# A change to a kernel

A Trainium2 kernel in raw Bass. Each change is traced through the code before it is run; then its result is given, and at the end why.

## The inputs

From the reference program:

~~~python
D_MODEL = 2048
BATCH = 1
SEQ = 256
DEPTH = 2
N_A_LAYERS = DEPTH // 2
N_B_LAYERS = DEPTH - N_A_LAYERS
RMS_EPS = 1e-6
L2_EPS = 1e-6
NEG_INF = -1e30
FORCE_SCORE = 1e4
GDN_QK_HEADS = 16
GDN_V_HEADS = 32
GDN_HEAD_DIM = 128
GDN_QK_DIM = GDN_QK_HEADS * GDN_HEAD_DIM
GDN_V_DIM = GDN_V_HEADS * GDN_HEAD_DIM
GDN_CONV_DIM = 2 * GDN_QK_DIM + GDN_V_DIM
GDN_CONV = 4
GDN_CHUNK = 64
GDN_IN_DIM = GDN_CONV_DIM + GDN_V_DIM + 2 * GDN_V_HEADS
NSA_HEADS = 16
NSA_KV_GROUPS = 4
NSA_HEADS_PER_GROUP = NSA_HEADS // NSA_KV_GROUPS
NSA_HEAD_DIM = 128
NSA_Q_DIM = NSA_HEADS * NSA_HEAD_DIM
NSA_IN_DIM = NSA_Q_DIM + 3 * NSA_HEADS
NSA_KV_DIM = 6 * NSA_KV_GROUPS * NSA_HEAD_DIM
CMP_BLOCK = 32
CMP_STRIDE = 16
CMP_HIDDEN = 256
SEL_BLOCK = 64
SEL_COUNT = 16
WINDOW = 512
Q_BLOCK = 128
SEL_RATIO = SEL_BLOCK // CMP_STRIDE
SEL_OVERLAP_W = (1.0, 2.0, 2.0, 2.0, 1.0)
FFN_HIDDEN = -(-8 * D_MODEL // (3 * 256)) * 256
kernel_name = "yoco_gdn_nsa_hybrid"
~~~

The reference program's inputs, by name, type and shape:

~~~text
x: float32 [1, 256, 2048]
mixer_norm_g: float32 [2, 2048]
ffn_norm_g: float32 [2, 2048]
ffn_w_gate_up: float32 [2, 2048, 11264]
ffn_w_down: float32 [2, 5632, 2048]
gdn_w_in: float32 [1, 2048, 12352]
gdn_conv_w: float32 [1, 4, 8192]
gdn_a_log: float32 [1, 32]
gdn_dt_bias: float32 [1, 32]
gdn_out_norm_g: float32 [1, 128]
gdn_w_out: float32 [1, 4096, 2048]
kv_norm_g: float32 [2048]
kv_w: float32 [2048, 3072]
cmp_pos: float32 [32, 128]
cmp_w1_k: float32 [4096, 256]
cmp_w2_k: float32 [256, 128]
cmp_w1_v: float32 [4096, 256]
cmp_w2_v: float32 [256, 128]
nsa_w_in: float32 [1, 2048, 2096]
nsa_w_out: float32 [1, 2048, 2048]
final_norm_g: float32 [2048]
~~~

## The kernel

This version passes the check below. Parts that the changes do not touch are left out, as marked.

~~~python
import concourse.bass as bass
from concourse import mybir
from contextlib import ExitStack
P = 128
SEQ, DM = 256, 2048
NT = SEQ // P
KT = DM // P
COLS = 512
CHK = 4
CHUNK = CHK * COLS
PIECE = CHUNK // 2
WS = 4
HEADS = 32
GROUPS = 8
# ... lines 15 to 23 left out
C_GDN = 16 * GROUPS
# ... lines 25 to 36 left out
RAW_FREE = [FFN_AT[kind, j] for j in range(4) for kind in ("11", "21", "pa", "pb")] + [24 + n for n in range(8)]
MORE = 8 * (FBLK - 1)
RING = 6
O_FFN0 = 2 * B_FFN0
O_KV, O_CMP, O_ATT, O_FFN1 = [2 * b + MORE for b in (B_KV, B_CMP, B_ATT, B_FFN1)]
O_END = 2 * CHUNKS + 2 * MORE
def surplus(o):
    return MORE * ((o >= O_KV - 8) + (o >= O_END - 8))
K_ID, K_TRI, K_ONE = [P * i for i in range(3)]
K_EPS = 3 * P
K_NH = K_EPS + 1
K_EARLY = 3 * P + 16
K_CAP, K_STRT, K_M1, K_M1T, K_LV = [K_EARLY + P * i for i in range(5)]
K_I32 = K_LV + QUADS * 32
K_C1 = K_I32 + 32
K_D1 = K_C1 + 32
K_D0 = K_D1 + P
K_CD = K_D1 + 2 * P
K_CV = K_CD + NT * CB
K_SL = K_CV + NT * CB
K_END = K_SL + 16
A_CONV, A_GAIN = 0, GROUPS * 32
A_ALOG = A_GAIN + 5 * KT
A_DT = A_ALOG + HEADS
A_ONG = A_DT + HEADS
A_POS = A_ONG + 1
A_END = A_POS + CMPB
GW = 36
AW = 28
# ... lines 66 to 77 stand in the diff
            {16 + n + n // 2 * 2: ("z", n) for n in range(8)} | {18 + n + n // 2 * 2: ("out", n) for n in range(8)}
    slots, part, n = {}, None, 0
    for word in GDN_PIECES[it].split():
        if word.isdigit():
            slots[int(word)], n = (part, n), n + 1
        else:
            part, n = word.rstrip("0123456789"), int(word.lstrip("abcdefghijklmnopqrstuvwxyz") or 0)
# ... lines 85 to 91 stand in the diff
        for part, n in (slots[hs] for hs in sorted(slots)):
            if n == 0 or (part in ("out", "old") and n % 2 == 0):
                turn = 1 - turn
            accs[it, part, n] = turn
# ... lines 96 to 102 stand in the diff
    GDN_PAIR |= {f"y{_lv}": 0, f"t{_lv}": 1}
def gdn_table(which, text):
    return sorted([(int(hs), name, GDN_PAIR.get(name), which) for hs, *names in (line.split() for line in
                  text.strip().split("\n")) for name in names], key=lambda e: e[0])
SOLVE_STEPS = gdn_table(SOLVE, """
    0 y0
    1 t0
    2 u0 conv_v0a
    3 y1 conv_v0b
    4 t1
    5 u1 conv_v1a y2 strict conv_v1b
    7 silu_v t2 u2
    10 y3
    11 t3 u3
    13 y4
    14 t4
    15 u4 v_t2 y5
    16 t5 u5 nw
    18 ru
    19 v0
    20 s
    21 ks
    22 v1 fill
    23 o
    26 osum
# ... lines 128 to 149 stand in the diff
    7 dif
    9 qk_t conv_qk0a
    11 conv_qk0b conv_qk1a
    12 conv_qk1b
    16 silu_qk
    17 squares
    18 ss
    19 decay
    22 qkn
    23 v_t beta
    24 qk1
    25 kkqk
    28 k_t
    29 nr init masks""")
FIRST_STEPS = gdn_table(ONCE, """
    8 gates1
    10 gates1b
    13 gates2""") + gdn_table(PREP, """
    8 qk_t conv_qk0a conv_qk0b
    9 conv_qk1a
    11 conv_qk1b
    12 silu_qk
    14 squares
    17 ss fill factors qkn
    20 v_t dif k_t
    21 beta kkqk decay
    22 qk1 nr init
    23 masks""")
SOLVE_1 = gdn_table(SOLVE, """
    0 y0
    1 t0
    2 u0 conv_v0a
    3 y1 conv_v0b
    4 t1
    5 u1 conv_v1a y2 strict conv_v1b
    7 silu_v t2 u2
    10 y3
    11 t3 u3
# ... lines 188 to 192 left out
    19 v0
    21 s
    23 ks v1
    24 o fill osum
    27 oscale
    31 o_t""")
PREP_1 = gdn_table(PREP, """
    1 factors
    9 dif qk_t conv_qk0a
    11 conv_qk0b conv_qk1a
    13 conv_qk1b
    16 silu_qk
    17 squares decay
    18 ss
    21 qkn
    22 beta
    23 v_t
    25 qk1
    26 kkqk k_t
    28 nr init
    29 masks""")
SOLVE_7 = gdn_table(SOLVE, """
    0 y0
    1 t0
    2 u0 conv_v0a
    3 y1 conv_v0b
    4 t1
    5 u1 conv_v1a y2 strict conv_v1b
    7 silu_v t2 u2
    10 y3
    11 t3 u3
    13 y4
    14 t4
# ... lines 226 to 236 stand in the diff
    9 dif qk_t conv_qk0a
    11 conv_qk0b conv_qk1a
    15 conv_qk1b
    16 silu_qk squares
    18 decay ss
    21 qkn
    22 beta
    24 v_t qk1
    25 kkqk
    26 k_t nr init
    28 masks""")
# ... lines 248 to 254 stand in the diff
    return [(name, p, which) for h, name, p, which in table if h == hs]
def att_run(part, g, lo=0, hi=8):
    return [(part, g, n) for n in range(lo, hi)]
ATT_ORDER = [piece for part, g in (("q", 0), ("q", 1), ("q", 2), ("out", 0), ("q", 3), ("out", 1), ("out", 2), ("out", 3))
             for piece in att_run(part, g)]
ATT_COUNTS = (8, 12, 12, 12, 10, 10)
ATT_PIECES = [ATT_ORDER[sum(ATT_COUNTS[:it]):sum(ATT_COUNTS[:it + 1])] for it in range(len(ATT_COUNTS))]
ATT_BASE = [sum(len(p) for p in ATT_PIECES[:it]) for it in range(len(ATT_PIECES))]
ATT_PAIR = {"gates": 0, "gates_f": 0, "sc1a": 0, "sc0a": 1, "sc1b": 0, "sc0b": 1, "pt1a": 0, "pt0a": 1, "pva": 0,
            "ptc": 1, "pvc": 1, "pt1b": 0, "pt0b": 1, "pvb": 0, "o_t": 0, "q_t": 1}
def att_table(text):
    return [(int(at), name, ATT_PAIR.get(name)) for at, *names in (line.split() for line in text.strip().split("\n"))
            for name in names]
ATT_ONCE = att_table("""
    7 gates
    8 q_t gates_f""")
ATT_CHAIN_1 = att_table("""
    0 sc1a mx1a sc0a sc1b mx0a scc
    3 scs sc0b
    4 mx1b mx0b pt0a pt1a
    6 ptc
    7 pva
    8 pt1b pt0b
    9 pvc pvb
    12 o_t
    14 q_t""")
ATT_CHAIN_2 = att_table("""
    0 sc1a sc0a
# ... lines 283 to 311 left out
    15 q_t""")
ATT_CHAINS = {0: ATT_ONCE, 1: ATT_CHAIN_1, 2: ATT_CHAIN_2, 3: ATT_CHAIN_3, 4: ATT_CHAIN_4, KVG + 1: []}
def att_steps(it, at):
    return [(name, p, it if name == "q_t" or it == 0 else it - 1) for s, name, p in ATT_CHAINS[it]
            if s == at and not (name == "q_t" and it == KVG)]
class Phase:
    def __init__(self, start, lists, lo=0, hi=0, body=()):
        self.start, self.lo, self.hi = dict(start), lo, hi
        self.per = {k: sum(q == k for q, _ in body) for k in start}
        self.base, self.index = {}, {}
        n = dict(start)
        its = sorted([i for i in lists if i < lo]) + (["body"] if hi > lo else []) + sorted(i for i in lists if i >= hi)
        for i in its:
            self.base[i] = dict(n)
            seen = {k: 0 for k in n}
            self.index[i] = {}
            for pair, name in (body if i == "body" else lists[i]):
                self.index[i][name] = (pair, seen[pair])
                seen[pair] += 1
            times = hi - lo if i == "body" else 1
            n = {k: n[k] + times * seen[k] for k in n}
        self.end = n
    def before(self, name, it):
        key = it if isinstance(it, int) and it in self.base else "body"
        pair, at = self.index[key][name]
        value = self.base[key][pair] + at
        return value if key != "body" else (it - self.lo) * self.per[pair] + value
    def after(self, name, it):
# ... lines 340 to 346 stand in the diff
            uses.append((f"a{gdn_acc(it, part, n)}", f"{part}{n // 2}"))
        if part in ("qk", "v", "z") and n == 7:
            uses.append((f"a{gdn_acc(it, part, n)}", part))
        uses += [(f"x{p}", m) for m, p, _ in gdn_steps(key, hs) if p is not None]
    return uses
def ffn_uses(up, down):
    uses = [("a0", "gate"), ("a1", "up")] if up else []
    uses = [("a0", "m16"), ("a1", "m57")] if up and down else uses
    uses += [(f"a{k % 2}", f"down{k}") for k in range(4)] if down else []
    return uses + ([("x0", "hid_t")] if up else [])
def att_uses(it):
    uses, pieces = [], ATT_PIECES[it]
    for at in range(16):
        if at < len(pieces):
            part, g, n = pieces[at]
            if part == "q" and n == 7:
                uses.append((f"a{g % 2}", f"q{g}"))
            if part == "out" and n % 2:
                uses.append((f"a{n // 2 % 2}", f"out{g}{n // 2}"))
        uses += [(f"x{p}", f"{name}{g}") for name, p, g in att_steps(it, at) if p is not None]
    return uses
NORM_USES = [(f"x{r % 2}", f"norm{r}") for r in range(4)]
KV_TURNED = (0, 1, 2, 4)
KV_ORDER = ["k k k k", "k k k k", "k k c k c k c", "k c k k c k", "k c k c c k k", "k k k k"]
def kv_chunks():
    out, cmp_ = [], 0
    for s, kinds in enumerate(KV_ORDER):
        k = 0
        for kind in kinds.split():
            out.append(("kv", s, k) if kind == "k" else ("cmp", cmp_ // 4, cmp_ % 4))
            k, cmp_ = k + (kind == "k"), cmp_ + (kind == "c")
    return out
KV_CHUNKS = kv_chunks()
KV_AT = {chunk: i for i, chunk in enumerate(KV_CHUNKS)}
HID_AT, W2_AT = ("kv", 4, 3), ("kv", 5, 1)
BLOCKS0_HI, BLOCKS1_HI, HC_OUT = ("kv", 1, 2), ("kv", 3, 0), (("kv", 3, 1), ("kv", 4, 2))
BLOCKS_AT = ((("kv", 1, 1), ("kv", 1, 2), ("kv", 1, 3)), (("kv", 2, 2), ("kv", 2, 3), ("kv", 3, 0)))
# ... lines 384 to 390 stand in the diff
NORM2 = Phase(FFN0.end, {0: NORM_USES})
KV = Phase(NORM2.end, {0: KV_USES})
NORM3 = Phase(KV.end, {0: NORM_USES})
ATTN = Phase(NORM3.end, {it: att_uses(it) for it in range(KVG + 2)})
NORM4 = Phase(ATTN.end, {0: NORM_USES})
FFN1 = Phase(NORM4.end, {0: ffn_uses(True, False), 1: ffn_uses(True, True), FBLK - 1: ffn_uses(True, True),
                         FBLK: ffn_uses(False, True)}, 2, FBLK - 1, ffn_uses(True, True))
class Chain:
    def __init__(self, eng, semaphore):
        self.eng, self.sem, self.n, self.seen = eng, semaphore, 0, 0
    def link(self, instruction):
        instruction.then_inc(self.sem, 1)
        self.n, self.seen = self.n + 1, self.seen + 1
        self.eng.wait_ge(self.sem, self.n)
    def loop(self, lo, hi, per, body):
        base = self.n
        with self.eng.Fori(lo, hi) as it:
            self.n, self.seen = (it - lo) * per + base, 0
            body(it)
            assert self.seen == per, (self.seen, per)
        self.n = base + (hi - lo) * per
def build(nc, stream, consts, params, tails, w2, gfin, x, xt, out):
    f32, f32r = mybir.dt.float32, mybir.dt.float32r
    ALU, ACT, AX = mybir.AluOpType, mybir.ActivationFunctionType, mybir.AxisListType
    MUL, ADD, SUB = ALU.mult, ALU.add, ALU.subtract
    ds = bass.ds
    D_SC = float(P) ** -0.5
    ONE = dict(start=True, stop=True)
    ctx = ExitStack()
    rows_dram = nc.dram_tensor("gdn_rows", (GROUPS, 1024), f32, kind="Internal").ap()
# ... lines 421 to 426 left out
    with ctx:
        RAW = sb("RAW", [P, RAWS, PIECE])
        W_HI, W_LO = (sb(n, [P, WS, PIECE], f32r) for n in ("W_HI", "W_LO"))
        X_HI, X_LO = (sb(n, [P, KT * SEQ], f32r) for n in ("X_HI", "X_LO"))
        A_HI, A_LO, B_HI, B_LO = (sb(n, [P, CHK * SEQ], f32r) for n in ("A_HI", "A_LO", "B_HI", "B_LO"))
# ... lines 432 to 437 left out
        GA, GP, CW, SM = sb("GA", [P, GROUPS * GW]), sb("GP", [P, GW]), sb("CW", [P, 32]), sb("SM", [P, 24])
# ... lines 439 to 470 left out
        S, kd = w(2064 + 10240, 512), w(2064 + 10752, 512)
# ... lines 472 to 485 left out
        BLOCKS = [((TR, UR), (NR, YQ)), ((A_HI, A_LO), (B_HI, B_LO))]
# ... lines 487 to 494 left out
        hn = tiles2(w(8 * 1024, NT * DM))
        gfs = w(2 * 1024, DM)
        fin_junk, fin_parts = w(4 * 1024, NT * DM), SM[:, 8:16]
        (in_head, in_const, in_masks, sm_zero, x_first, tail_in, w2_in, fin_in, pad_zero, hi_ready, lo_ready, w_used, x_hi, sumsq, rstd, tail_hi, tail_lo,
         gate_abs, gate_exp, gate_ea, gate_ln, gate_g, gate_cum, gate_fac, rows_out, rows_in, conv_done, silu_done, sq_done, rb_done,
         qkn_done, qk1_done, cw_ready, gp_ready, dif_done, exp_done, n_ready, n_hi, n_strict, tu_fill, tu_ready, nc_done, nm_done, u_turned, u_ready, osq_done, osum_done,
         ors_done, o_scaled, act_hi, xp_done, xp_hi, xp_lo, mx_done, p_exp, sc_max, sc_exp, pc_ready,
         att_done, fin_mean, y_dve, y_act, out_done, dve_chain, pool_chain,
         t_done, m1_out, mix, silu_f, hid_done, z_step, z_hi, z_lo, act_lo, cmp_out, t0_done, h_t0) = (sem(n) for n in (
             "in_head in_const in_masks sm_zero x_first tail_in w2_in fin_in pad_zero hi_ready lo_ready w_used x_hi sumsq rstd tail_hi tail_lo "
             "gate_abs gate_exp gate_ea gate_ln gate_g gate_cum gate_fac rows_out rows_in conv_done silu_done sq_done rb_done "
             "qkn_done qk1_done cw_ready gp_ready dif_done exp_done n_ready n_hi n_strict tu_fill tu_ready nc_done nm_done u_turned u_ready osq_done osum_done "
             "ors_done o_scaled act_hi xp_done xp_hi xp_lo mx_done p_exp sc_max sc_exp pc_ready "
             "att_done fin_mean y_dve y_act out_done dve_chain pool_chain "
             "t_done m1_out mix silu_f hid_done z_step z_hi z_lo act_lo cmp_out t0_done h_t0").split())
        x_in = [sem(f"x_in{i}") for i in range(NT)]
        xt_in = [sem(f"xt_in{i}") for i in range(4)]
        raw_full = [sem(f"raw_full{i}") for i in range(RING)]
        acc_out = [sem(f"acc_out{i}") for i in range(2)]
        side_full = [sem(f"side_full{i}") for i in range(2)]
        c_out = [sem(f"c_out{i}") for i in range(NT)]
        side_out = [sem(f"side_out{i}") for i in range(2)]
        def wait_past(eng, semaphore, n):
            if not (isinstance(n, int) and n == 0):
                eng.wait_ge(semaphore, n)
        def gdn_c(it):
            counts = {n: len(gdn_slots(n)) for n in range(GROUPS + 2)}
            return sum(counts[n] for n in range(it)) if isinstance(it, int) else it * 32 + (counts[0] + counts[1] - 64)
        def gdn_pieces(it):
# ... lines 524 to 530 stand in the diff
            return {0: ob, FBLK: ob + 32 * FBLK - 40}[it] if isinstance(it, int) and it in (0, FBLK) else it * 32 + (ob - 16)
        def ffn_raw(base, it):
            return it * 24 + (2 * base - 8)
        def raw_at(base, it, wrap, kind, piece):
            if kind == "d" and wrap:
                tile, sem_, n = raw_piece(piece), raw_full[piece % RAWS], 4 * (FBLK - 1) + piece // RAWS + 1
                return tile, sem_, 16 * n + ffn_loads(base)
            s = piece % RING
            tile = RAW[:, s, :] if s < RAWS else raw_more[s - RAWS]
            n = it * 64 + (64 * (wrap - 1) + 16 * (piece // RING + 1))
            return tile, raw_full[s], n + (ffn_loads(base) if s < RAWS else 64 * (FBLK - 1) * (base == B_FFN1))
        def ffn_loads(base):
            return (2 * base + 16) * (16 // RAWS) - (32 * (FBLK - 1) if base == B_FFN1 else 0)
        def kv_done(*chunk):
            return O_KV + 2 * KV_AT[chunk] + 2
        def ffn_ahead(it, e):
            if e < 32:
                return FFN_OPS[e], 0
            last = isinstance(it, int) and it == FBLK - 1
            return (("d", e - 32, e - 32) if last else FFN_OPS[e - 32]), 1
        def att_act(g):
            return (TR, UR) if g % 2 else (A_HI, A_LO)
        def att_last(g):
            return O_ATT + 1 + [p for it in ATT_PIECES for p in it].index(("out", g, 7))
        def raw_piece(h):
            return RAW[:, h % RAWS, :]
        def products(pe, c, h, acc, hi, lo, first, last, base=0):
            pe.wait_ge(lo_ready, c + (h + 1))
            for q in range(2):
# ... lines 560 to 583 left out
        def tail_tensor(pe, nth, n):
            wait_past(pe, side_out[0], n)
            pe.wait_ge(tail_lo, nth + 1)
            for kt in range(KT):
                both = (A_HI, A_LO)[kt // 8][:, kt % 8 * P:(kt % 8 + 1) * P]
# ... lines 589 to 621 left out
        def gdn_step_tensor(pe, name, p, g, it):
            if p is None:
                return
            wait_past(pe, side_out[p], GDN.before(name, it))
            dst = SIDE[p]
            kind, lv = name[0], int(name[1:]) if name[1:].isdigit() else None
            if name == "gates1":
                pe.wait_ge(in_const, 16)
                tail_tensor(pe, 0, GDN.before(name, it))
            elif name == "gates1b":
                tail_fold(pe, GDN.before(name, it), E)
# ... lines 633 to 642 left out
            elif name == "qk_t":
                pe.wait_ge(acc_out[gdn_acc(it, "qk", 7)], GDN.after("qk", it))
                turn(by_block(tokraw), p)
            elif name == "v_t":
                pe.wait_ge(acc_out[gdn_acc(it, "v", 7)], GDN.after("v", it))
# ... lines 648 to 698 left out
            elif name == "v0":
                gdn_done(pe, "ru", it)
                unit_products(p, UF, vb, 4)
            elif name == "s":
                gdn_done(pe, "v0", it)
# ... lines 704 to 706 left out
            elif name == "ks":
# ... lines 708 to 715 left out
            elif name == "v1":
                gdn_done(pe, "ks", it)
                unit_products(p, UF, vb[:, 512:1024], 4, 512)
            elif name == "o":
                gdn_done(pe, "v1", it)
# ... lines 721 to 726 left out
        def gdn_tensor(pe, it):
            c, pieces = gdn_c(it), gdn_pieces(it)
            first, last = (isinstance(it, int) and it == n for n in (0, GROUPS + 1))
            for hs in range(32):
                part, n, h = pieces.get(hs, (None, 0, 0))
                acc, k = gdn_acc(it, part, n), n // 2
                if part in ("out", "old"):
                    if n % 2 == 0:
                        pe.wait_ge(acc_out[acc], GDN.before(f"{part}{k}", it))
                    if n == 0 and isinstance(it, int) and it >= GROUPS:
                        gdn_done(pe, "o_t", it - 1)
                    products(pe, c, h, acc, *gdn_act(it - 2 if part == "out" else it - 3), True, True)
                    if n % 2 and k and last and part == "out":
                        norm_tensor(pe, NORM1, k - 1, (gdn_acc(it, part, n - 2), GDN.after(f"out{k - 1}", it)))
                elif part:
                    if n == 0:
                        wait_past(pe, acc_out[acc], GDN.before(part, it))
                    if n % 2 == 0 and first and part == "qk":
                        pe.wait_ge(x_first, k + 1)
                    products(pe, c, h, acc, X_HI, X_LO, k == 0, k == 3, 4 * k)
                for name, p, w_ in gdn_steps(it, hs):
                    gdn_step_tensor(pe, name, p, it - 1 if w_ == SOLVE else it, it)
            if last:
                norm_tensor(pe, NORM1, 3, (gdn_acc(it, "out", 7), GDN.after("out3", it)))
# ... lines 751 to 778 left out
        def last_products(pe, c):
            for t in range(NT):
                dst = ACC[1][:, t * COLS:(t + 1) * COLS]
                for h in (30, 31):
                    if t == 0:
                        pe.wait_ge(lo_ready, c + (h + 1))
                    for q in range(2):
                        at = (2 * (h % 2) + q) * SEQ + t * P
                        wh, wl = (b[:, h % WS, q * COLS:(q + 1) * COLS] for b in (W_HI, W_LO))
                        m = three(dst, B_HI[:, at:at + P], B_LO[:, at:at + P], wh, wl, h == 30 and q == 0, h == 31 and q == 1)
# ... lines 789 to 792 left out
        def ffn_tensor(pe, ph, ob, norm, it, nxt):
            c = ffn_c(ob, it)
            first = isinstance(it, int) and it == 0
            final_ = isinstance(it, int) and it == FBLK
# ... lines 797 to 803 left out
            for e in range(0 if first or final_ else 24):
# ... lines 805 to 811 left out
                if e == 1 and isinstance(it, int) and it == 1:
# ... lines 813 to 815 left out
            for k in range(0 if first else 4):
# ... lines 817 to 819 left out
                if k == (2 if isinstance(it, int) and it == FBLK - 1 else 3) and not final_:
# ... lines 821 to 825 left out
                for half in range(2):
                    products(pe, c, 24 + 2 * k + half, k % 2, *((B_HI, B_LO) if final_ else (A_HI, A_LO)), True, True)
# ... lines 828 to 978 left out
        def split_hi(act, c, h):
            if isinstance(c, int) and c + h >= O_END:
                return
            more = surplus(c + h) if isinstance(c, int) else 0
            act.wait_ge(raw_full[h % RAWS], (c - 2 * more if more else c) * (16 // RAWS) + 16 * (h // RAWS + 1))
            if not (isinstance(c, int) and c + h < WS):
# ... lines 985 to 1019 left out
        def act_in_scalar(act, p, n, used, gain=1.0, to=None):
            act.wait_ge(w_used, used)
            act.wait_ge(side_full[p], n)
            nc.scalar.activation((to or A_HI)[:, :], SIDE[p][:, :], ACT.Copy, scale=gain).then_inc(act_hi, 1)
        def pairs64(buf):
            return buf[:, :].rearrange("p (k two n) -> p k two n", two=2, n=64)
        def tail_scalar(act, nth, raw):
            act.wait_ge(tail_in, 16 * nth + 16)
            for half, buf in enumerate((A_HI, A_LO)):
                i = nc.scalar.activation(pairs64(buf)[:, :, 0, :], units(raw[:, half * 512:half * 512 + 512], 64), ACT.Copy)
            i.then_inc(tail_hi, 1)
        def gdn_step_scalar(act, name, p, g, it, used):
            n = GDN.after(name, it) if p is not None else None
# ... lines 1033 to 1070 left out
            elif name == "silu_v":
# ... lines 1072 to 1077 left out
            elif name == "fill":
                nc.scalar.activation(units(TR[:, :])[:, :, 1::2], every(K_ID)[:, :, 1::2], ACT.Copy).then_inc(tu_fill, 1)
            elif name == "qk1":
                act.wait_ge(qkn_done, g + 1)
                if not (isinstance(it, int) and it == 0):
                    gdn_done(act, "ks", it)
# ... lines 1084 to 1128 left out
                    i = nc.scalar.activation(band(TR[:, :], 2, 64)[:, :, 0:64], band(SIDE[p][:, :], 0, 64)[:, :, 0:64],
                                             ACT.Copy, scale=-1.0)
                i.then_inc(side_out[p], 1)
            elif kind == "u":
                act.wait_ge(u_turned, g * LEVELS + (lv + 1))
                if lv < QUADS - 1:
                    for r in range(4):
                        i = nc.scalar.activation(units(UQ[:, :], 32)[32 * r:32 * r + 32, :, :], quad(UF, r), ACT.Copy)
                elif lv == QUADS - 1:
                    nc.scalar.activation(UB[:, :].rearrange("p (u a n) -> p u a n", a=2, n=32), odd(units(UF)), ACT.Copy)
                    i = nc.scalar.activation(UR[:, :], UF, ACT.Copy)
                elif lv == QUADS:
                    for q in range(2):
                        i = nc.scalar.activation(quad(UR[:, :], 2 * q, 2 * q + 1), quad(UF, 2 * q, 2 * q + 1), ACT.Copy)
                else:
                    i = nc.scalar.activation(band(UR[:, :], 0, 64)[:, :, 64:P], band(UF, 0, 64)[:, :, 64:P], ACT.Copy)
                i.then_inc(u_ready, 1)
            elif name == "v0":
                take_out(act, p, n, VN[:, 0:512], SIDE[p][:, 0:512])
            elif name == "s":
                take_out(act, p, n, S, SIDE[p][:, 0:512])
            elif name == "v1":
                take_out(act, p, n, VN[:, 512:1024], SIDE[p][:, 0:512])
            elif name == "osum":
                gdn_done(act, "o", it)
                nc.scalar.activation(UF, ES, ACT.Square).then_inc(osq_done, 1)
            elif name == "o_t":
                act_in_scalar(act, p, n, used, ong_col, to=gdn_act(g)[0])
# ... lines 1157 to 1165 stand in the diff
                part, n, h = pieces.get(hs, (None, 0, 0))
                if first and hs == 4:
                    squares(act, 0, None, [junk, junk])
                    act.wait_ge(in_const, 16)
                    tail_scalar(act, 0, tailraw)
                if part in ("qk", "v", "z") and n == 7:
                    act.wait_ge(w_used, c + (h + 1))
                    if first:
                        act.wait_ge(rstd, 1)
                    if part == "z":
                        wait_past(act, o_scaled, LATE_Z if isinstance(it, int) and it == GROUPS else it)
                        stripe_out(gdn_acc(it, part, n), zs, rstd_c, ACT.Silu)
                    else:
                        stripe_out(gdn_acc(it, part, n), tokraw, rstd_c)
                if part == "out" and n % 2 and n > 1 and last:
                    norm_scalar(act, NORM1, 1, n // 2 - 1, 1)
                for name, p, w_ in gdn_steps(it, hs):
                    gdn_step_scalar(act, name, p, it - 1 if w_ == SOLVE else it, it, a_free)
                if held is not None:
                    split_hi(act, c, held)
                held = h + WS if part and hs in HI_HELD and not first and not last else None
                if part and held is None:
                    split_hi(act, c, h + WS)
            if last:
                norm_scalar(act, NORM1, 1, 3, 1)
                squares(act, 1, GDN.end, [junk, junk])
        def stripe_squares(act, ph, k):
            act.wait_ge(acc_out[k % 2], ph.after(f"down{k}", FBLK))
# ... lines 1194 to 1216 left out
        def ffn_scalar(act, ph, base, ob, it, nrm, nxt):
            c = ffn_c(ob, it)
            first, last, final_ = (isinstance(it, int) and it == n for n in (0, FBLK - 1, FBLK))
# ... lines 1220 to 1236 left out
            for e in range(0 if first or final_ else 24):
# ... lines 1238 to 1241 left out
                if e == 1 and isinstance(it, int) and it == 1:
                    take_out(act, 0, ph.after("hid_t", 0), hid_t)
                    act.wait_ge(side_out[0], ph.after("hid_t", 0))
                    nc.scalar.activation(A_HI[:, :], hid_t, ACT.Copy).then_inc(act_hi, 1)
            for k in range(0 if first else 4):
# ... lines 1247 to 1250 left out
                if k == (2 if last else 3) and not final_:
                    take_out(act, 0, ph.after("hid_t", it), hid_t)
                    if last:
                        act.wait_ge(side_out[0], ph.after("hid_t", it))
                        nc.scalar.activation(B_HI[:, :], hid_t, ACT.Copy).then_inc(act_hi, 1)
# ... lines 1256 to 1267 left out
            if not final_:
                act.wait_ge(w_used, c + 32)
                act.wait_ge(side_out[0], ph.after("hid_t", it))
                nc.scalar.activation(A_HI[:, :], hid_t, ACT.Copy).then_inc(act_hi, 1)
# ... lines 1272 to 1377 left out
        def split_lo(dve, c, h):
            if isinstance(c, int) and c + h >= O_END:
# ... lines 1380 to 1403 left out
        def act_in_vector(dve, p, nth, gain=None, to=None):
            dve.wait_ge(act_hi, nth)
            to_hi, to_lo = to or (A_HI, A_LO)
# ... lines 1407 to 1412 left out
        def tail_vector(dve, nth, raw):
            dve.wait_ge(tail_hi, nth + 1)
            for half, buf in enumerate((A_HI, A_LO)):
# ... lines 1416 to 1472 left out
        def gdn_step_vector(dve, link, name, p, g, it):
            n = GDN.after(name, it) if p is not None else None
# ... lines 1475 to 1534 left out
            elif name == "strict":
# ... lines 1536 to 1544 left out
            elif kind == "u":
# ... lines 1546 to 1549 left out
                for r, c in {4: ((1, 0), (3, 2)), 5: ((2, 0), (2, 1), (3, 0), (3, 1))}.get(lv, ()):
# ... lines 1551 to 1560 left out
            elif name == "ks":
# ... lines 1562 to 1572 left out
            elif name == "osum":
# ... lines 1574 to 1576 left out
            elif name == "oscale":
                if isinstance(it, int) and it == GROUPS:
                    dve.wait_ge(acc_out[gdn_acc(it, "z", 7)], GDN.after("z", it))
# ... lines 1580 to 1584 left out
        def gdn_vector(dve, link, it):
            c, pieces = gdn_c(it), gdn_pieces(it)
            first, last = (isinstance(it, int) and it == n for n in (0, GROUPS + 1))
            held = None
            for hs in range(32):
                part, n, h = pieces.get(hs, (None, 0, 0))
                if first and hs == 5:
                    dve.wait_ge(in_const, 16)
                    tail_vector(dve, 0, tailraw)
                if part in ("out", "old") and n % 2:
                    add_to_h(dve, c + (h + 1), gdn_acc(it, part, n), n // 2)
                    if part == "out" and n > 1 and last:
                        norm_vector(dve, NORM1, 1, n // 2 - 1, 1)
                for name, p, w_ in gdn_steps(it, hs):
                    gdn_step_vector(dve, link, name, p, it - 1 if w_ == SOLVE else it, it)
                if held is not None:
                    split_lo(dve, c, held)
                held = h + WS if part and hs in LO_HELD and not first and not last else None
                if part and held is None:
                    split_lo(dve, c, h + WS)
            if last:
                norm_vector(dve, NORM1, 1, 3, 1)
        def ffn_lo(dve, ph, base, ob, it, e):
# ... lines 1608 to 1613 left out
            else:
                src = {"13": t13, "24": t24}.get(kind, raw)
# ... lines 1616 to 1661 left out
        def ffn_vector(dve, ph, base, ob, norm, it, hi0, nxt, link=None):
            c = ffn_c(ob, it)
            first, final_ = (isinstance(it, int) and it == n for n in (0, FBLK))
# ... lines 1665 to 1688 left out
            for e in range(0 if first or final_ else 24):
                if e == 20:
                    hid_lo(it, A_HI, A_LO)
# ... lines 1692 to 1704 left out
            for k in range(0 if first else 4):
# ... lines 1706 to 1726 left out
                if k == 2 and isinstance(it, int) and it == FBLK - 1:
                    hid_lo(FBLK, B_HI, B_LO)
# ... lines 1729 to 1805 left out
        def att_step_vector(dve, link, name, p, g, it):
# ... lines 1807 to 1863 left out
            elif name == "o_t":
                act_in_vector(dve, p, g + (GROUPS + FBLK + 1), to=att_act(g))
# ... lines 1866 to 1890 left out
        def _(sp):
# ... lines 1892 to 1914 left out
            def feed(first, end, more=0):
                with sp.Fori(2 * first // RAWS, 2 * end // RAWS) as i:
# ... lines 1917 to 1919 left out
            def feed_ffn(base, ob):
# ... lines 1921 to 1926 left out
                for p in range(24):
                    next_piece(1, p, p - RAWS + 1 if p < RAWS else free[p])
                with sp.Fori(2, FBLK) as it:
                    for p in range(24):
                        next_piece(it, p, free[p])
                for p in range(8):
                    sp.wait_ge(lo_ready, ffn_c(ob, FBLK) + 24 + (free[p] if p < RAWS else p - RAWS + 1))
                    load_piece(base + C_FFN - 4 + p // 2, p)
            feed(RAWS, B_FFN0 + 8)
            feed_ffn(B_FFN0, O_FFN0)
            feed(B_KV, B_KV + 8, MORE)
            sp.wait_ge(w_used, O_KV)
            sp.wait_ge(sumsq, 6)
            sp.dma_start(w2s, w2).then_inc(w2_in, 16)
            sp.dma_start(tailraw2, tails[:, KT * 64:]).then_inc(tail_in, 16)
            feed(B_KV + 8, B_FFN1 + 8, MORE)
            feed_ffn(B_FFN1, O_FFN1)
            sp.dma_start(gfs, gfin).then_inc(fin_in, 16)
            for t, half, by_act, by_dve in ((0, 0, 2, 0), (0, 1, 0, 2), (1, 0, 0, 3), (1, 1, 3, 4)):
                cols = slice(half * 1024, (half + 1) * 1024)
                if by_act:
                    sp.wait_ge(y_act, by_act)
                if by_dve:
                    sp.wait_ge(y_dve, by_dve)
                sp.dma_start(out[t * P:(t + 1) * P, cols], hn[:, t, cols]).then_inc(out_done, 16)
            sp.wait_ge(out_done, 16 * 4)
        @block.tensor
        def _(pe):
# ... lines 1955 to 1962 stand in the diff
            ffn_tensor(pe, FFN0, O_FFN0, NORM1, 0, None)
            pe.wait_ge(z_lo, 2)
            ffn_tensor(pe, FFN0, O_FFN0, NORM1, 1, None)
            with pe.Fori(2, FBLK - 1) as it:
                ffn_tensor(pe, FFN0, O_FFN0, NORM1, it, None)
            ffn_tensor(pe, FFN0, O_FFN0, NORM1, FBLK - 1, None)
            ffn_tensor(pe, FFN0, O_FFN0, NORM1, FBLK, NORM2)
            kv_tensor(pe)
            for it in range(KVG + 2):
                att_tensor(pe, it)
            ffn_tensor(pe, FFN1, O_FFN1, NORM4, 0, None)
            pe.wait_ge(z_lo, 4)
            ffn_tensor(pe, FFN1, O_FFN1, NORM4, 1, None)
            with pe.Fori(2, FBLK - 1) as it:
                ffn_tensor(pe, FFN1, O_FFN1, NORM4, it, None)
            ffn_tensor(pe, FFN1, O_FFN1, NORM4, FBLK - 1, None)
            ffn_tensor(pe, FFN1, O_FFN1, NORM4, FBLK, None)
        @block.scalar
        def _(act):
            act.wait_ge(sm_zero, 1)
            nc.scalar.activation(SM[:, 23:24], SM[:, 22:23], ACT.Copy)
            act.wait_ge(in_head, 16)
            for r in range(4):
                first_scalar(act, r)
                split_hi(act, 0, r)
# ... lines 1988 to 1995 stand in the diff
            ffn_scalar(act, FFN0, B_FFN0, O_FFN0, 0, 2, None)
            ffn_scalar(act, FFN0, B_FFN0, O_FFN0, 1, 2, None)
            with act.Fori(2, FBLK - 1) as it:
                ffn_scalar(act, FFN0, B_FFN0, O_FFN0, it, 2, None)
            ffn_scalar(act, FFN0, B_FFN0, O_FFN0, FBLK - 1, 2, None)
            ffn_scalar(act, FFN0, B_FFN0, O_FFN0, FBLK, 2, (NORM2, 2, 2))
            kv_scalar(act)
            tail_scalar(act, 1, tailraw2)
            for it in range(KVG + 2):
                att_scalar(act, it)
            ffn_scalar(act, FFN1, B_FFN1, O_FFN1, 0, 4, None)
            ffn_scalar(act, FFN1, B_FFN1, O_FFN1, 1, 4, None)
            with act.Fori(2, FBLK - 1) as it:
                ffn_scalar(act, FFN1, B_FFN1, O_FFN1, it, 4, None)
            ffn_scalar(act, FFN1, B_FFN1, O_FFN1, FBLK - 1, 4, None)
            ffn_scalar(act, FFN1, B_FFN1, O_FFN1, FBLK, 4, None)
        @block.vector
        def _(dve):
            chain = Chain(dve, dve_chain)
            dve.memset(SM[:, :], 0.0).then_inc(sm_zero, 1)
            dve.memset(cin[:, :, 0:3], 0.0)
            dve.memset(YQ[:, :].bitcast(f32), 0.0).then_inc(pad_zero, 1)
            dve.wait_ge(pad_zero, 1)
            dve.wait_ge(sm_zero, 1)
            dve.wait_ge(in_head, 16)
            for r in range(4):
                first_vector(dve, r)
# ... lines 2023 to 2029 stand in the diff
            ffn_vector(dve, FFN0, B_FFN0, O_FFN0, NORM1, 0, GROUPS, None)
            ffn_vector(dve, FFN0, B_FFN0, O_FFN0, NORM1, 1, GROUPS, None)
            with dve.Fori(2, FBLK - 1) as it:
                ffn_vector(dve, FFN0, B_FFN0, O_FFN0, NORM1, it, GROUPS, None)
            ffn_vector(dve, FFN0, B_FFN0, O_FFN0, NORM1, FBLK - 1, GROUPS, None)
            ffn_vector(dve, FFN0, B_FFN0, O_FFN0, NORM1, FBLK, GROUPS, (NORM2, 2, 2))
            kv_vector(dve)
            tail_vector(dve, 1, tailraw2)
            for it in range(KVG + 2):
                att_vector(dve, chain.link, it)
            done = GROUPS + FBLK + KVG
            ffn_vector(dve, FFN1, B_FFN1, O_FFN1, NORM4, 0, done, None)
            ffn_vector(dve, FFN1, B_FFN1, O_FFN1, NORM4, 1, done, None)
            with dve.Fori(2, FBLK - 1) as it:
                ffn_vector(dve, FFN1, B_FFN1, O_FFN1, NORM4, it, done, None)
            ffn_vector(dve, FFN1, B_FFN1, O_FFN1, NORM4, FBLK - 1, done, None)
            ffn_vector(dve, FFN1, B_FFN1, O_FFN1, NORM4, FBLK, done, None, chain.link)
        @block.gpsimd
        def _(pool):
            chain = Chain(pool, pool_chain)
            pool.wait_ge(in_const, 16)
            rstd_pool(pool, chain.link, 0)
            with pool.Fori(1, GROUPS + 1) as it:
                gdn_pool(pool, it)
            for nth in range(1, 4):
                rstd_pool(pool, chain.link, nth)
            for t in range(NT):
                pool.wait_ge(fin_mean, t + 1)
                nc.gpsimd.tensor_tensor(rstd_c[:, t:t + 1], sumsq_c[:, t:t + 1], minus_half[:, t:t + 1],
                                        ALU.pow).then_inc(rstd, 1)
def constants():
# ... lines 2061 to 2077 left out
    for t in range(NT):
        tok = (t * P + i)[:, None]
        key = np.arange((t + 1) * P)[None]
        if t == NT - 1:
            K[:, K_D1:K_D1 + 2 * P] = np.where(key <= tok, tok - key, FAR)
# ... lines 2083 to 2090 left out
def layout(inputs):
# ... lines 2092 to 2106 left out
    for it in range(GROUPS + 2):
        slots = gdn_slots(it)
        for part, n in (slots[hs] for hs in sorted(slots) if slots[hs][1] % 2 == 0):
            kts = [2 * n]
            if part == "qk":
# ... lines 2112 to 2115 left out
            elif part == "z":
                put(chunked(win, kts, 4 * QK + COLS * min(it, GROUPS - 1)))
# ... lines 2118 to 2141 left out
    for part, g, n in (piece for it in ATT_PIECES for piece in it if piece[2] % 2 == 0):
# ... lines 2143 to 2147 left out
    for g in range(GROUPS):
# ... lines 2149 to 2181 left out
~~~

## The check

Each version is built for the chip and then run in the instruction-level simulator with its race detector on. The run must end, and the outputs must be finite and agree with the reference within bounds. A version can fail by a data race, a semaphore race, a deadlock, NaN or inf, wrong values, a read of memory that it has not written, or a refusal by the build. The simulator fills memory that was never written with NaN and refuses most reads of bytes that still belong to an earlier tile.

## Change 1, to the kernel above

~~~diff
--- before.py
+++ after.py
@@ -66,12 +66,15 @@
 PREP, SOLVE, OUT, ONCE = "prep", "solve", "out", "once"
 GDN_ACC = {"qk": 1, "v": 0, "z": 1}
 LATE_Z = GROUPS - 1
+EDGE = LATE_Z - 1
+OWN = (0, 1, EDGE, LATE_Z, GROUPS, GROUPS + 1)
 PIECES_0 = "qk 0 1 2 3 4 6 7 8 v 9 10 11 12 13 14 15 16 z 17 18 20 21 23 25 27 29"
 PIECES_1 = "qk 0 1 2 3 4 5 6 7 v 8 9 10 11 12 13 14 15 z 16 18 20 22 25 28 29 30"
-PIECES_7 = "qk 0 1 2 3 4 5 6 7 v 8 9 10 11 12 13 14 16 out 18 20 25 30"
-PIECES_8 = "old4 0 1 2 3 z 4 5 6 8 9 10 11 12 out 13 14 15 16 18 19 20 26"
+PIECES_6 = "qk 0 1 2 3 4 5 6 7 v 8 9 10 11 12 13 14 15 z 16 17 21 22 24 25 29 30 out 18 20 26 28"
+PIECES_7 = "qk 0 1 2 3 4 5 6 7 v 8 9 10 11 12 13 14 15 old4 16 18 20 22 out 23 25 27 30"
+PIECES_8 = "old4 0 1 2 3 z 4 5 6 7 8 9 10 11 out 12 13 14 15 16 18 19 26"
 PIECES_9 = "out 0 1 2 3 4 5 6 7"
-GDN_PIECES = {0: PIECES_0, 1: PIECES_1, LATE_Z: PIECES_7, GROUPS: PIECES_8, GROUPS + 1: PIECES_9}
+GDN_PIECES = {0: PIECES_0, 1: PIECES_1, EDGE: PIECES_6, LATE_Z: PIECES_7, GROUPS: PIECES_8, GROUPS + 1: PIECES_9}
 def gdn_slots(it):
     if it not in GDN_PIECES:
         return {n: ("qk", n) for n in range(8)} | {8 + n: ("v", n) for n in range(8)} | \
@@ -85,7 +88,7 @@
     return slots
 def gdn_accs():
     accs, turn = {}, 0
-    for it in sorted(GDN_PIECES):
+    for it in sorted(it for it in GDN_PIECES if it != EDGE):
         slots = gdn_slots(it)
         if it == LATE_Z:
             turn = 0
@@ -96,7 +99,7 @@
     return accs
 ACCS = gdn_accs()
 def gdn_acc(it, part, n):
-    return ACCS.get((it, part, n), 0) if isinstance(it, int) and it in GDN_PIECES else GDN_ACC.get(part, 0)
+    return ACCS.get((it, part, n), 0) if isinstance(it, int) and it in GDN_PIECES and it != EDGE else GDN_ACC.get(part, 0)
 GDN_PAIR = {"gates1": 0, "gates1b": 0, "gates2": 0, "qk_t": 1, "ss": 1, "k_t": 0, "kkqk": 1, "v_t": 1, "v_t2": 1,
             "nw": 1, "ru": 0, "v0": 1, "s": 0, "ks": 1, "v1": 0, "o": 0, "o_t": 1}
 for _lv in range(LEVELS):
@@ -128,22 +131,26 @@
     27 oscale
     31 o_t""")
 LAST_STEPS = gdn_table(SOLVE, """
-    0 y0 t0 u0 conv_v0a
-    2 y1 t1 u1 conv_v0b
-    3 y2 strict
-    4 t2 u2 conv_v1a
+    0 y0
+    1 t0 u0 conv_v0a
+    2 y1 conv_v0b
+    3 t1 u1
+    4 y2 strict conv_v1a
+    5 t2 u2 conv_v1b
     6 y3
-    7 t3 u3 conv_v1b silu_v
+    7 t3 u3 silu_v
     8 y4
     9 t4 u4
     10 v_t2 y5
     11 t5
     12 u5 nw
     13 ru
-    14 v0 s
-    15 ks
-    16 v1 o
-    18 osum oscale
+    14 v0
+    15 s
+    16 ks
+    17 v1
+    18 o osum
+    19 oscale
     20 o_t""")
 PREP_STEPS = gdn_table(PREP, """
     1 factors
@@ -226,11 +233,12 @@
     15 u4 v_t2 y5
     16 t5 u5 nw
     18 ru
-    19 v0
-    21 s ks
-    23 v1 fill o
-    24 osum
-    25 oscale
+    20 v0
+    21 s
+    22 ks
+    23 v1 fill
+    25 o osum
+    26 oscale
     30 o_t""")
 PREP_7 = gdn_table(PREP, """
     1 factors
@@ -248,7 +256,7 @@
 HI_HELD = ()
 LO_HELD = (1, 2, 4, 6, 14)
 def gdn_steps(it, hs):
-    table = {0: FIRST_STEPS, 1: SOLVE_1 + PREP_1, LATE_Z: SOLVE_7 + PREP_7, GROUPS: LAST_STEPS,
+    table = {0: FIRST_STEPS, 1: SOLVE_1 + PREP_1, EDGE: SOLVE_STEPS + PREP_STEPS, LATE_Z: SOLVE_7 + PREP_7, GROUPS: LAST_STEPS,
              GROUPS + 1: []}.get(it) if isinstance(it, int) else None
     if table is None:
         table = SOLVE_STEPS + PREP_STEPS
@@ -340,7 +348,7 @@
         return self.before(name, it) + 1
 def gdn_uses(it):
     uses, slots = [], gdn_slots(it)
-    key = it if it in (0, 1, LATE_Z, GROUPS, GROUPS + 1) else None
+    key = it if it in OWN else None
     for hs in range(32):
         part, n = slots.get(hs, (None, 0))
         if part in ("out", "old") and n % 2:
@@ -384,7 +392,7 @@
 KV_USES = [(f"a{_k % 2}", f"kv{_k}") for _k in range(6)] + \
     [("x0", "kv_t0"), ("x0", "kv_t2"), ("x0", "hid_t"), ("x0", "kv_t4"), ("x1", "kv_t1"), ("x1", "w2")]
 ZERO = {"a0": 0, "a1": 0, "x0": 0, "x1": 0}
-GDN = Phase(ZERO, {i: gdn_uses(i) for i in (0, 1, LATE_Z, GROUPS, GROUPS + 1)}, 2, LATE_Z, gdn_uses(2))
+GDN = Phase(ZERO, {i: gdn_uses(i) for i in OWN}, 2, EDGE, gdn_uses(2))
 NORM1 = Phase(GDN.end, {0: NORM_USES})
 FFN0 = Phase(NORM1.end, {0: ffn_uses(True, False), 1: ffn_uses(True, True), FBLK - 1: ffn_uses(True, True),
                          FBLK: ffn_uses(False, True)}, 2, FBLK - 1, ffn_uses(True, True))
@@ -524,7 +532,7 @@
             slots = gdn_slots(it if isinstance(it, int) else 2)
             return {hs: (*slots[hs], h) for h, hs in enumerate(sorted(slots))}
         def gdn_act(g):
-            return (B_HI, B_LO) if isinstance(g, int) and g == GROUPS - 2 else (A_HI, A_LO)
+            return (B_HI, B_LO) if isinstance(g, int) and g in (EDGE - 1, LATE_Z) else (A_HI, A_LO)
         def gdn_done(eng, name, it):
             eng.wait_ge(side_out[GDN_PAIR[name]], GDN.after(name, it))
         def ffn_c(ob, it):
@@ -1157,9 +1165,9 @@
         def gdn_scalar(act, it):
             c, pieces = gdn_c(it), gdn_pieces(it)
             first, last = (isinstance(it, int) and it == n for n in (0, GROUPS + 1))
-            a_part = "old" if isinstance(it, int) and it == GROUPS else "out"
+            a_part = "old" if isinstance(it, int) and it in (LATE_Z, GROUPS) else "out"
             a_free = c + max([h + 1 for part, n, h in pieces.values() if part == a_part] or [16])
-            if isinstance(it, int) and it == LATE_Z:
+            if isinstance(it, int) and it == EDGE:
                 a_free = c
             held = None
             for hs in range(32):
@@ -1955,8 +1963,9 @@
             gdn_tensor(pe, 0)
             pe.wait_ge(pad_zero, 1)
             gdn_tensor(pe, 1)
-            with pe.Fori(2, LATE_Z) as it:
+            with pe.Fori(2, EDGE) as it:
                 gdn_tensor(pe, it)
+            gdn_tensor(pe, EDGE)
             gdn_tensor(pe, LATE_Z)
             gdn_tensor(pe, GROUPS)
             gdn_tensor(pe, GROUPS + 1)
@@ -1988,8 +1997,9 @@
             gdn_scalar(act, 0)
             act.wait_ge(pad_zero, 1)
             gdn_scalar(act, 1)
-            with act.Fori(2, LATE_Z) as it:
+            with act.Fori(2, EDGE) as it:
                 gdn_scalar(act, it)
+            gdn_scalar(act, EDGE)
             gdn_scalar(act, LATE_Z)
             gdn_scalar(act, GROUPS)
             gdn_scalar(act, GROUPS + 1)
@@ -2023,7 +2033,8 @@
                 split_lo(dve, 0, r)
             gdn_vector(dve, chain.link, 0)
             gdn_vector(dve, chain.link, 1)
-            chain.loop(2, LATE_Z, 13, lambda it: gdn_vector(dve, chain.link, it))
+            chain.loop(2, EDGE, 13, lambda it: gdn_vector(dve, chain.link, it))
+            gdn_vector(dve, chain.link, EDGE)
             gdn_vector(dve, chain.link, LATE_Z)
             gdn_vector(dve, chain.link, GROUPS)
             gdn_vector(dve, chain.link, GROUPS + 1)
~~~

### Trace

1. Hunks, in order.
 - Constants: EDGE = 6 and OWN. New PIECES_6; PIECES_7 and PIECES_8 rewritten; GDN_PIECES gains 6.
 - `gdn_accs` / `gdn_acc`: iteration 6 is skipped and uses the body's ACC halves.
 - LAST_STEPS: slots respread. SOLVE_7: v0 to oscale move later.
 - `gdn_steps`, `gdn_uses`, the GDN Phase: 6 is peeled and the body is 2..5. This touches all acc_out and side_out counts.
 - `gdn_act`: B_HI/B_LO for groups 5 and 7 (was 6); A otherwise.
 - `gdn_scalar`: `a_part` is "old" for 7 and 8; `a_free = c` moves from 7 to 6 (w_used waits).
 - Tensor, scalar and vector blocks: loops end at EDGE, with one extra call for 6.

2. Piece counts.
 - Iteration 6: qk 8, v 8, z 8, out 4 = 28. Iteration 7: 8 + 8 + old 4 + out 4 = 24. Iteration 8: old 4 + z 8 + out 8 = 20. Iteration 9: 8.
 - Before, 6, 7 and 8 held 32, 20 and 20, also 72 in all. The stream length and O_FFN0 stay.
 - Iterations 0 and 1 hold 24 each, so c(2) = 48, c(6) = 176, c(7) = 204, c(8) = 228, c(9) = 248, and the end is 256.
 - Ring slots use `h % WS` with WS = 4, and `raw_full[h % RAWS]`. `s < RAWS` under RING 6 and `16 // RAWS` point to a divisor of 4. Every c is a multiple of 4, so local h and global index agree.

3. Do pairs stay adjacent in the stream? `layout` emits one chunk at each even n, and the consumer takes h in sorted hs.
 - Iteration 6 after v: z0 z1 (16, 17), out0 out1 (18, 20), z2 z3 (21, 22), z4 z5 (24, 25), out2 out3 (26, 28), z6 z7 (29, 30). Every pair is adjacent and starts at even h.
 - Iteration 7: old4 to old7 at 16, 18, 20, 22, then out0 to out3 at 23, 25, 27, 30. These are adjacent too.
 - The rows that `layout` picks for "old" are among the omitted lines. On the tensor side `gdn_act(it - 2 if part == "out" else it - 3)` is generic.

4. Is every output piece done once? Group 4: out 0-3 in iteration 6, old 4-7 in 7 (7 - 3 = 4). Group 5: out 0-3 in 7, old 4-7 in 8. Group 6: all eight in 8. Group 7: all eight in 9. Complete.

5. ACC halves.
 - Iteration 6: qk on 1, v on 0, z on 1, out on 0. z and out interleave on different halves.
 - Iteration 7 from turn 0: qk 1, v 0, old2 1, old3 0, out0 1, out1 0. Iteration 8: old2 1, old3 0, z 1, out 0, 1, 0, 1. Iteration 9: 0, 1, 0, 1.
 - `gdn_uses` and `gdn_tensor` both call `gdn_acc`. Each out pair waits `acc_out[acc], GDN.before(...)`; qk, v and z wait at n == 0. For example, out0 in 6 waits for v's drain and out1 for out0's.
 - No half is reused before its drain.

6. Phase indices. The order is 0, 1, body 2..5, 6, 7, 8, 9. `before` uses the body formula for symbolic `it`, and the list for the ints in OWN. A reference from 6 to 5 falls to "body" with (5 - 2) * per, which is exact. Iteration 6 names only out0 and out1, and its loops ask only for pieces that exist.

7. Chain. `chain.loop(2, EDGE, 13, ...)` runs the same body, so the assertion of 13 sees the same links; base then rises by 4 * 13, and iteration 6 links with plain integers.

8. A/B lifetimes, the riskiest part. `o_t` in iteration i writes `gdn_act(i - 1)`.
 - Iteration 5 writes group 4 to A. Iteration 6 reads A for out 0-3 and writes group 5 to B at slot 31, with `a_free = c`. No printed GDN line has read B before that.
 - Iteration 7 reads A (old, group 4) and B (out, group 5). Its o_t, group 6 into A, waits `w_used` for c + 20: old pieces have h 16 to 19. All readers of group 4 are then complete.
 - Iteration 8 reads B (old, h 0-3) and A (out, group 6). Its o_t, group 7 into B, waits c + 4, so group 5 is spent.
 - Iteration 9 reads B, group 7.
 - The lo half: `act_in_vector` waits `act_hi`, which follows ACT's w_used wait, so the order carries over.

9. Is the write ordered before its read? In 7, out0 at slot 23 has no `gdn_done`. But t0 at slot 1 is on pair 1 and waits `side_out[1]` for everything before it, o_t of iteration 6 included. In 8 and 9, n == 0 waits `gdn_done(pe, "o_t", it - 1)`. Closed.

10. Could something else use B while group 5 sits there through iteration 7? The passing code kept group 6 in B during iteration 8, which runs SOLVE steps but no PREP steps. Now PREP_7 runs with B live. The printed B users outside GDN are BLOCKS, `last_products` and the last FFN blocks. Some PREP bodies are omitted, so a scratch use of B there cannot be excluded, though no printed line shows one. FFN code is issued after `squares(act, 1, GDN.end, ...)`, hence after iteration 9's reads on ACT.

11. zs. In 6, z7 at slot 30 waits `o_scaled` >= 6. Oscale in 6 is at slot 27 and is the sixth, so this can be met without anything later in ACT's order. In 8, z7 at slot 11 waits 7, given by oscale at slot 26 of iteration 7. Oscale in 8 waits for z's drain. No cycle.

12. tokraw. v7 in iteration 7 is stored at slot 15, formerly 16. The store waits w_used past that product, which follows qk_t (slot 9) on TensorE; the Trainium skill's TensorE page has matmuls complete in program order. The old readers are finished.

13. SOLVE_7 order. o moves from 23 to 25, so v_t and qk1 (24) now precede it. Does qk1 overwrite operands of o?
 - ACT's qk1 waits `gdn_done(act, "ks", it)`, and ks (22) precedes it. That printed wait is on ks and not on o, so ACT was never ordered behind o by it even when o stood at 23. Any DVE part of qk1 is omitted and could have relied on DVE having drained o.
 - v_t before o already occurs in iteration 1 (23 against 24).
 - kkqk at 25 follows o, because SOLVE entries come first in the table; k_t and nr at 26 follow it too.

14. Deadlock in LAST_STEPS and slot 25 of 7. v0, s, ks, v1, o, osum, oscale, o_t keep dependency order. "o osum" in one slot: ACT waits for o's drain, which needs v1, taken by ACT earlier. "u" follows "t" follows "y" at each level. Held splits at hs 1, 2, 4, 6, 14 are flushed one slot later, and every such hs is a piece in 6, 7 and 8. Iteration 6's z7 (h 27) is split at h 23, slot 25. No cycle appears.

15. Weighing. Counts, pairing, ACC halves, buffer lifetimes and waits all agree. The riskiest new access is group 5 in B during iteration 7, closed by `a_free` (c + 4 in iteration 8) and by t0's side_out wait. What remains is a possible race from an omitted PREP use of B, or from qk1 preceding o. A pass is forecast.

Verdict before the run: it passes the check (chance of passing: 79 in 100).

### Result

The version passed the check. It also gave the right result on a Trainium2 chip.

## Why change 1 passed

A near version failed with a data race:

~~~text
RaceCondition: Single-core race (core 0)
READ(W_LO) without proper synchronization with prior op WRITE(W_LO) which is DVE instruction #855, but this READ is only synchronized with DVE instructions through #854.
Prior Instruction I-13544 : DVE TensorTensor wait:S[hi_ready]>=205 out=[dt.float32r@W_LO_set:[[4096, 128], [1, 1024]]] in=[dt.float32@RAW_set:[[4096, 128], [1, 1024]], dt.float32@W_HI_set:[[4096, 128], [1, 1024]]] op=AluOpType.subtract  update:S[lo_ready]++1
[cut]
~~~

From that version to this one:

~~~diff
--- before.py
+++ after.py
@@ -71,7 +71,7 @@
 PIECES_0 = "qk 0 1 2 3 4 6 7 8 v 9 10 11 12 13 14 15 16 z 17 18 20 21 23 25 27 29"
 PIECES_1 = "qk 0 1 2 3 4 5 6 7 v 8 9 10 11 12 13 14 15 z 16 18 20 22 25 28 29 30"
-PIECES_6 = "qk 0 1 2 3 4 5 6 7 v 8 9 10 11 12 13 14 15 z 16 17 21 23 24 26 28 30 out 19 20"
-PIECES_7 = "qk 0 1 2 3 4 5 6 7 v 8 9 10 11 12 13 14 15 old2 16 18 20 22 23 25 out 27 30"
-PIECES_8 = "old2 0 1 2 3 4 5 z 6 7 8 9 10 11 12 13 out 14 15 16 17 18 19 20 26"
+PIECES_6 = "qk 0 1 2 3 4 5 6 7 v 8 9 10 11 12 13 14 15 z 16 17 21 22 24 25 29 30 out 18 20 26 28"
+PIECES_7 = "qk 0 1 2 3 4 5 6 7 v 8 9 10 11 12 13 14 15 old4 16 18 20 22 out 23 25 27 30"
+PIECES_8 = "old4 0 1 2 3 z 4 5 6 7 8 9 10 11 out 12 13 14 15 16 18 19 26"
 PIECES_9 = "out 0 1 2 3 4 5 6 7"
 GDN_PIECES = {0: PIECES_0, 1: PIECES_1, EDGE: PIECES_6, LATE_Z: PIECES_7, GROUPS: PIECES_8, GROUPS + 1: PIECES_9}
~~~

Each engine counts pieces locally within an iteration and picks a weight slot by local index, `h % WS` with WS = 4 (printed in `last_products`), while `lo_ready` counts globally, `c + (h + 1)`. The code therefore requires every base c, where an iteration starts, to be a multiple of 4. `gdn_c` sums the slot counts. Here iterations 6, 7 and 8 hold 28, 24 and 20 pieces, so c is 176, 204, 228 and then 248, all multiples of 4.

The near version's `PIECES_6` has only two out pieces, so iterations 6, 7 and 8 hold 26, 24 and 22, and c(7) is 202, c(8) 226. Iteration 6 prefetches pieces 26 to 29 for iteration 7 under its own numbering: piece 28, global 204, goes to slot 0. The vector write in the message waits `hi_ready` >= 205, which is that piece.

Iteration 7 then takes h = 0 from slot 0 after `lo_ready` >= 203, while that slot's write brings the count to 205. The message reports exactly an unordered W_LO read after this write; it does not name the reader, likely this first product. The slot would also hold the wrong piece (not run). The new `PIECES_6` has four out pieces, which restores the multiple of 4.

The trace in hindsight. One detail is false: step 1 has v0 to oscale of SOLVE_7 all move later, but s stays at 21 and v1 and fill at 23; nothing rests on it. Step 2 decided it: "Every c is a multiple of 4" is precisely what the near version broke, though step 15 ranked group 5 in B as the riskiest access. Step 2's reading of RAWS as a divisor of 4 was inferred; the message's RAW row of 4096 words, with 1024-word pieces, makes it 4. The pass settles the doubts of steps 10 and 13 for the simulator: no race was reported from a PREP use of B or from qk1 ahead of o. Both rested on left-out PREP lines. The "old" rows of `layout` in step 3, also left out, are settled by the right result.

To carry over. When a schedule edit moves pieces between iterations that index a weight ring by local count, recompute each iteration's global base and check that it is a multiple of the ring size, not only that the total is unchanged.
